# Expert weight streaming: unit loads split into three pieces, each with its own semaphore and slot release

A Trainium2 kernel in raw Bass, reviewed for correctness before it was run.

## The reference

~~~python
import math
import jax, jax.numpy as jnp
from jax import lax
import numpy as np
D_MODEL = 1024
BATCH = 1
SEQ = 512
DEPTH = 1
DEC_BATCH = 1
DEC_SEQ = 256
PAST_LEN = 128
SSM_EXPAND = 2
D_INNER = SSM_EXPAND * D_MODEL
SSM_HEAD_DIM = 64
SSM_HEADS = D_INNER // SSM_HEAD_DIM
SSM_GROUPS = 8
HEADS_PER_GROUP = SSM_HEADS // SSM_GROUPS
D_STATE = 128
CONV_K = 5
CHUNK = 128
CONV_CH = D_INNER + 2 * SSM_GROUPS * D_STATE
DT_MIN = 1e-3
DT_MAX = 1e-1
POOL_WIDTH = D_MODEL
POOL_WINDOWS = (2, 4, 8, 16)
POOL_GROUPS = len(POOL_WINDOWS)
POOL_GROUP_DIM = POOL_WIDTH // POOL_GROUPS
N_EXPERTS = 16
CAPACITY_FACTOR = 2
EXPERT_FF = 2816
EPS = 1e-6
IN_COLS = D_INNER + CONV_CH + 2 * SSM_HEADS + POOL_WIDTH + 2 * D_MODEL
kernel_name = "hybrid_ssd_pool_ec_encoder"
def rms_norm(x, w):
    xf = x.astype(jnp.float32)
    y = xf * lax.rsqrt(jnp.mean(xf * xf, axis=-1, keepdims=True) + EPS)
    return (y * w.astype(jnp.float32)).astype(x.dtype)
def grouped_rms_norm(y, w):
    b, l, d = y.shape
    yf = y.astype(jnp.float32).reshape(b, l, SSM_GROUPS, d // SSM_GROUPS)
    yf = yf * lax.rsqrt(jnp.mean(yf * yf, axis=-1, keepdims=True) + EPS)
    return (yf.reshape(b, l, d) * w.astype(jnp.float32)).astype(y.dtype)
def centred_dwconv(u, w, b):
    pad = CONV_K // 2
    y = lax.conv_general_dilated(
        u, w[:, None, :].astype(u.dtype), window_strides=(1,), padding=[(pad, pad)],
        dimension_numbers=("NWC", "WIO", "NWC"), feature_group_count=u.shape[-1])
    return y + b.astype(u.dtype)
def ssd_scan(xh, dt, a, bm, cm):
    bsz, seq, _, p = xh.shape
    nc = seq // CHUNK
    g, r, n = SSM_GROUPS, HEADS_PER_GROUP, D_STATE
    xdt = (xh.astype(jnp.float32) * dt[..., None]).reshape(bsz, nc, CHUNK, g, r, p)
    acum = jnp.cumsum((dt * a).reshape(bsz, nc, CHUNK, g, r), axis=2)
    bc = bm.astype(jnp.float32).reshape(bsz, nc, CHUNK, g, n)
    cc = cm.astype(jnp.float32).reshape(bsz, nc, CHUNK, g, n)
    seg = acum[:, :, :, None] - acum[:, :, None, :]
    lower = jnp.tril(jnp.ones((CHUNK, CHUNK), dtype=bool))[:, :, None, None]
    decay = jnp.exp(jnp.where(lower, seg, -jnp.inf))
    cb = jnp.einsum("bclgn,bcsgn->bclsg", cc, bc)
    y_diag = jnp.einsum("bclsgr,bcsgrp->bclgrp", cb[..., None] * decay, xdt)
    d_end = jnp.exp(acum[:, :, -1:] - acum)
    d_chunk = jnp.exp(acum[:, :, -1])
    d_start = jnp.exp(acum)
    def step(state, inp):
        x_c, b_c, c_c, de_c, dc_c, ds_c = inp
        y_off = jnp.einsum("blgn,bgrpn,blgr->blgrp", c_c, state, ds_c)
        new_state = state * dc_c[..., None, None] + jnp.einsum("blgn,blgr,blgrp->bgrpn", b_c, de_c, x_c)
        return new_state, y_off
    xs = (jnp.moveaxis(xdt, 1, 0), jnp.moveaxis(bc, 1, 0), jnp.moveaxis(cc, 1, 0),
          jnp.moveaxis(d_end, 1, 0), jnp.moveaxis(d_chunk, 1, 0), jnp.moveaxis(d_start, 1, 0))
    init = jnp.zeros((bsz, g, r, p, n), jnp.float32)
    _, y_off = lax.scan(step, init, xs)
    y = y_diag + jnp.moveaxis(y_off, 0, 1)
    return y.reshape(bsz, seq, SSM_HEADS, p)
def ssd_branch(z, xbc, dt_f_raw, dt_b_raw, conv_w, conv_b, dt_bias_f, dt_bias_b,
               a_log_f, a_log_b, d_skip, ssm_norm_w, w_ssm_out):
    bsz, seq, _ = z.shape
    xbc = jax.nn.silu(centred_dwconv(xbc, conv_w, conv_b))
    xs, bm, cm = jnp.split(xbc, [D_INNER, D_INNER + SSM_GROUPS * D_STATE], axis=-1)
    xh = xs.reshape(bsz, seq, SSM_HEADS, SSM_HEAD_DIM)
    bm = bm.reshape(bsz, seq, SSM_GROUPS, D_STATE)
    cm = cm.reshape(bsz, seq, SSM_GROUPS, D_STATE)
    dt_f = jax.nn.softplus(dt_f_raw.astype(jnp.float32) + dt_bias_f.astype(jnp.float32))
    dt_b = jax.nn.softplus(dt_b_raw.astype(jnp.float32) + dt_bias_b.astype(jnp.float32))
    a_f = -jnp.exp(a_log_f.astype(jnp.float32))
    a_b = -jnp.exp(a_log_b.astype(jnp.float32))
    y_f = ssd_scan(xh, dt_f, a_f, bm, cm)
    flip = lambda t: jnp.flip(t, axis=1)
    y_b = flip(ssd_scan(flip(xh), flip(dt_b), a_b, flip(bm), flip(cm)))
    y = y_f + y_b + xh.astype(jnp.float32) * d_skip.astype(jnp.float32)[:, None]
    y = y.reshape(bsz, seq, D_INNER).astype(z.dtype)
    y = grouped_rms_norm(y * jax.nn.silu(z), ssm_norm_w)
    return y @ w_ssm_out
def pool_branch(u, w_pool, pool_scale):
    bsz, seq, _ = u.shape
    uf = u.astype(jnp.float32).reshape(bsz, seq, POOL_GROUPS, POOL_GROUP_DIM)
    csum = jnp.concatenate([jnp.zeros((bsz, 1, POOL_GROUPS, POOL_GROUP_DIM), jnp.float32),
                            jnp.cumsum(uf, axis=1)], axis=1)
    pos = jnp.arange(seq)
    outs = []
    for gi, win in enumerate(POOL_WINDOWS):
        lo = win // 2
        hi = win - lo
        start = jnp.clip(pos - lo, 0, seq)
        end = jnp.clip(pos + hi, 0, seq)
        cg = csum[:, :, gi]
        cnt = (end - start).astype(jnp.float32)[None, :, None]
        outs.append((cg[:, end] - cg[:, start]) / cnt - uf[:, :, gi])
    pooled = jnp.stack(outs, axis=2).astype(u.dtype)
    mixed = jnp.einsum("blgc,gcd->blgd", pooled, w_pool)
    return mixed.reshape(bsz, seq, POOL_WIDTH) * pool_scale
def expert_choice_ffn(h, w_router, w_gate, w_up, w_down):
    bsz, seq, d = h.shape
    t = h.reshape(bsz * seq, d)
    n_tok = bsz * seq
    cap = CAPACITY_FACTOR * n_tok // N_EXPERTS
    probs = jax.nn.softmax(t.astype(jnp.float32) @ w_router.astype(jnp.float32), axis=-1)
    aff, idx = lax.top_k(probs.T, cap)
    xe = t[idx]
    hid = jax.nn.silu(jnp.einsum("ecd,edf->ecf", xe, w_gate)) * jnp.einsum("ecd,edf->ecf", xe, w_up)
    ye = jnp.einsum("ecf,efd->ecd", hid, w_down) * aff[..., None].astype(h.dtype)
    out = jnp.zeros_like(t).at[idx.reshape(-1)].add(ye.reshape(-1, d))
    return out.reshape(bsz, seq, d)
def encoder_layer(x, norm_mix_w, w_in, conv_w, conv_b, dt_bias_f, dt_bias_b, a_log_f, a_log_b,
                  d_skip, ssm_norm_w, w_ssm_out, w_pool, pool_scale, w_o, norm_ffn_w,
                  w_router, w_gate, w_up, w_down):
    h = rms_norm(x, norm_mix_w)
    proj = h @ w_in
    o1 = D_INNER
    o2 = o1 + CONV_CH
    o3 = o2 + SSM_HEADS
    o4 = o3 + SSM_HEADS
    o5 = o4 + POOL_WIDTH
    o6 = o5 + D_MODEL
    z, xbc, dt_f, dt_b, u_pool, g_a, g_b = jnp.split(proj, [o1, o2, o3, o4, o5, o6], axis=-1)
    y_a = ssd_branch(z, xbc, dt_f, dt_b, conv_w, conv_b, dt_bias_f, dt_bias_b,
                     a_log_f, a_log_b, d_skip, ssm_norm_w, w_ssm_out)
    y_b = pool_branch(u_pool, w_pool, pool_scale)
    merged = jax.nn.sigmoid(g_a) * y_a + jax.nn.sigmoid(g_b) * y_b
    x = x + merged @ w_o
    x = x + expert_choice_ffn(rms_norm(x, norm_ffn_w), w_router, w_gate, w_up, w_down)
    return x
def setup_inputs(seed: int = 0) -> dict:
    key = jax.random.key(seed)
    ks = jax.random.split(key, 24)
    f32 = jnp.float32
    def nrm(k, shape, scale):
        return jax.random.normal(k, shape, f32) * scale
    x_prompt = nrm(ks[0], (BATCH, SEQ, D_MODEL), 1.0)
    x_sample = nrm(ks[1], (DEC_BATCH, DEC_SEQ, D_MODEL), 1.0)
    norm_mix_w = 1.0 + nrm(ks[2], (DEPTH, D_MODEL), 0.02)
    w_in = nrm(ks[3], (DEPTH, D_MODEL, IN_COLS), D_MODEL ** -0.5)
    conv_w = nrm(ks[4], (DEPTH, CONV_K, CONV_CH), CONV_K ** -0.5)
    conv_b = nrm(ks[5], (DEPTH, CONV_CH), 0.02)
    dt_init = jnp.exp(jax.random.uniform(ks[6], (2, DEPTH, SSM_HEADS), f32,
                                         math.log(DT_MIN), math.log(DT_MAX)))
    dt_bias = dt_init + jnp.log(-jnp.expm1(-dt_init))
    a_log = jnp.log(jax.random.uniform(ks[7], (2, DEPTH, SSM_HEADS), f32, 1.0, 16.0))
    d_skip = 1.0 + nrm(ks[8], (DEPTH, SSM_HEADS), 0.1)
    ssm_norm_w = 1.0 + nrm(ks[9], (DEPTH, D_INNER), 0.02)
    w_ssm_out = nrm(ks[10], (DEPTH, D_INNER, D_MODEL), D_INNER ** -0.5)
    w_pool = nrm(ks[11], (DEPTH, POOL_GROUPS, POOL_GROUP_DIM, POOL_GROUP_DIM), POOL_GROUP_DIM ** -0.5)
    pool_scale = 1.0 + nrm(ks[12], (DEPTH, POOL_WIDTH), 0.02)
    w_o = nrm(ks[13], (DEPTH, D_MODEL, D_MODEL), D_MODEL ** -0.5)
    norm_ffn_w = 1.0 + nrm(ks[14], (DEPTH, D_MODEL), 0.02)
    w_router = nrm(ks[15], (DEPTH, D_MODEL, N_EXPERTS), D_MODEL ** -0.5)
    w_gate = nrm(ks[16], (DEPTH, N_EXPERTS, D_MODEL, EXPERT_FF), D_MODEL ** -0.5)
    w_up = nrm(ks[17], (DEPTH, N_EXPERTS, D_MODEL, EXPERT_FF), D_MODEL ** -0.5)
    w_down = nrm(ks[18], (DEPTH, N_EXPERTS, EXPERT_FF, D_MODEL), EXPERT_FF ** -0.5)
    norm_final_w = 1.0 + nrm(ks[19], (D_MODEL,), 0.02)
    return {
        "x_prompt": x_prompt, "x_sample": x_sample,
        "norm_mix_w": norm_mix_w, "w_in": w_in, "conv_w": conv_w, "conv_b": conv_b,
        "dt_bias_f": dt_bias[0], "dt_bias_b": dt_bias[1],
        "a_log_f": a_log[0], "a_log_b": a_log[1], "d_skip": d_skip,
        "ssm_norm_w": ssm_norm_w, "w_ssm_out": w_ssm_out,
        "w_pool": w_pool, "pool_scale": pool_scale, "w_o": w_o,
        "norm_ffn_w": norm_ffn_w, "w_router": w_router,
        "w_gate": w_gate, "w_up": w_up, "w_down": w_down,
        "norm_final_w": norm_final_w,
    }
def reference(x_prompt, x_sample, norm_mix_w, w_in, conv_w, conv_b, dt_bias_f, dt_bias_b,
              a_log_f, a_log_b, d_skip, ssm_norm_w, w_ssm_out, w_pool, pool_scale, w_o,
              norm_ffn_w, w_router, w_gate, w_up, w_down, norm_final_w):
    def trunk(x):
        for i in range(DEPTH):
            x = encoder_layer(x, norm_mix_w[i], w_in[i], conv_w[i], conv_b[i],
                              dt_bias_f[i], dt_bias_b[i], a_log_f[i], a_log_b[i], d_skip[i],
                              ssm_norm_w[i], w_ssm_out[i], w_pool[i], pool_scale[i], w_o[i],
                              norm_ffn_w[i], w_router[i], w_gate[i], w_up[i], w_down[i])
        return rms_norm(x, norm_final_w)
    y_prompt = trunk(x_prompt)
    y_sample = trunk(x_sample)
    return (y_prompt, y_sample)
_drawn_inputs = setup_inputs
def setup_inputs(seed=0):
    import zlib
    import numpy as np
    out = dict(_drawn_inputs(seed))
    spreads = {}
    factors = {'conv_b': 2.965,
     'ssm_norm_w': 4.114,
     'pool_scale': 4.732,
     'norm_ffn_w': 3.979,
     'norm_final_w': 2.836}
    for name, (base, spread) in spreads.items():
        noise = np.random.default_rng([zlib.crc32(name.encode()), seed]).standard_normal(out[name].shape)
        drawn = base * np.exp(spread * noise) if base else spread * noise
        out[name] = __import__('jax').numpy.asarray(drawn.astype(out[name].dtype))
    for name, factor in factors.items():
        out[name] = (out[name] * factor).astype(out[name].dtype)
    return out
~~~

## The kernel before

This version passed the check below.

Parts that the change does not touch are left out, as marked.

~~~python
from contextlib import ExitStack
import concourse.bass as bass
from concourse import mybir
F32 = mybir.dt.float32
F32R = mybir.dt.float32r
I32 = mybir.dt.int32
ALU = mybir.AluOpType
ACT = mybir.ActivationFunctionType
AX_X = mybir.AxisListType.X
SP, Pool, Activation, PE, DVE = (mybir.EngineType.SP, mybir.EngineType.Pool, mybir.EngineType.Activation,
                                 mybir.EngineType.PE, mybir.EngineType.DVE)
P = 128
D = 1024
KD = D // P
SEQS = (512, 256)
T = sum(SEQS)
NT = T // P
NTP = SEQS[0] // P
G = 8
H = 4
HD = 64
GW = H * HD
NH = 2 * G * H
TAPS = 5
CONV_IN = 2 + SEQS[0] + 4 + SEQS[1] + 2
CONV_OUT = CONV_IN - (TAPS - 1)
PARTS = 4 * 3 + NT
NQ = 4
WINDOWS = (2, 4, 8, 16)
PB = 8
POOL_IN = PB + SEQS[0] + 2 * PB + SEQS[1] + PB
E = 16
CAPS = tuple(2 * s // E for s in SEQS)
SLOTS = sum(CAPS)
FT = 2816 // P
UNITS = (2,) * 5 + (1,) + (2,) * 5 + (1,)
NU = len(UNITS)
RAW = 3
UT = max(UNITS)
TURN_AT = 5
UW = UT * P * (2 * KD + KD)
EPS = 1e-6
ACUM, DT, DTDE, DS, DC = range(5)
LOG_TERMS = 9
DEC = 3
STATE_STEPS = ((0, 3), (1, 2), (2, 1), (4, 5))
STATE_FROM = (None, 0, 1, None)
FWD_STATE = {1: 0, 2: 1, 3: 2, 5: 3}
BWD_STATE = {2: 0, 1: 1, 0: 2, 4: 3}
# ... lines 50 to 66 left out
class Alloc:
# ... lines 68 to 71 left out
    def sb(self, name, shape, dt=F32):
        return self.ctx.enter_context(self.nc.sbuf_tensor(name, shape, dt))
    def ps(self, name, shape):
        return self.ctx.enter_context(self.nc.psum_tensor(name, shape, F32))
    def sem(self, name):
        if self.clear:
            self.taken.append(self.nc.alloc_semaphore(name))
            return self.taken[-1]
        return self.ctx.enter_context(self.nc.semaphore(name))
    def sems(self, *names):
        return [self.sem(n) for n in names]
def prepare(nc, A, cst, h_hi, h_lo, head_tab, acs):
    with ExitStack() as ctx:
# ... lines 85 to 142 left out
        def _(act):
# ... lines 144 to 161 left out
            for d, src in enumerate((p_bc, p_T)):
                act.wait_ge(s_cumT, d + 1)
                act.activation(acT[:, d].rearrange("r c l -> r (c l)"), src[0:G * H, 0:T], ACT.Copy).then_inc(s_copy, 1)
            act.wait_ge(s_de, 1)
            act.activation(v[:], v[:], ACT.Exp).then_inc(s_act, 1)
# ... lines 167 to 243 left out
def mixer(nc, A, cst, h_hi, h_lo, head_tab, acs, ys):
    with ExitStack() as ctx:
# ... lines 246 to 299 left out
        def _(sp):
            sp.dma_start(conv_tab[:], A["conv_tab"]).then_inc(m_par, 16)
            sp.dma_start(skip_tab[:], A["d_skip"]).then_inc(m_par, 16)
            def load(g, m):
                if not (is0(g) and m < 2):
                    sp.wait_ge(s_wl, 6 * g + (m - 1))
                src = A["w_x"][bass.ds(g, 1), m].rearrange("g p n -> p (g n)")
                sp.dma_start(raw[:, m % 2], src).then_inc(s_raw[m % 2], 16)
            for m in range(6):
                load(0, m)
# ... lines 310 to 357 left out
        def _(act):
            def high(g, m):
                act.wait_ge(s_raw[m % 2], 48 * g + 16 * (m // 2 + 1))
                if not is0(g) or m in (2, 3):
                    act.wait_ge(s_proj, 6 * g + (m - 3 if m < 2 else m - 1 if m < 4 else 0))
                act.activation(unit(g, m, 0), raw[:, m % 2], ACT.Copy).then_inc(s_wh, 1)
            def to_pad(g, j):
                act.wait_ge(s_proj, 6 * g + (j + 1))
# ... lines 366 to 375 left out
            def tanh_z(g, j):
                lo, hi = (0, NTP) if j == 4 else (NTP, NT)
                act.wait_ge(s_proj, 6 * g + (j + 1))
                if not is0(g):
                    act.wait_ge(s_yz, 6 * g + (hi - NT))
                act.activation(zs[:, lo:hi, :].rearrange("p c w -> p (c w)"), pp[j % 2][:, 0:(hi - lo) * GW],
                               ACT.Tanh, scale=0.5).then_inc(s_zt, 1)
# ... lines 383 to 480 left out
        def _(pe):
            def project(g, n):
                j, part = divmod(n, 3) if n < 12 else ((4, n - 12) if n < 16 else (5, n - 16))
                last = part == (2, 2, 2, 2, 3, 1)[j]
                if part == 0:
                    if j >= 2:
                        pe.wait_ge(s_pad, 4 * g + (j - 1))
                    elif not is0(g):
                        pe.wait_ge(s_zs, 2 * g + (j - 1))
                    pe.wait_ge(s_wl, 6 * g + min(j + 1, 5) + (j >= 4))
                if j < 4:
                    n0, n1 = (SEQS[0], T) if last else (0, SEQS[0])
# ... lines 493 to 581 left out
        def _(dve):
            def low(g, m):
                dve.wait_ge(s_wh, 6 * g + (m + 1))
                dve.tensor_tensor(unit(g, m, 1), raw[:, m % 2], unit(g, m, 0).bitcast(F32), ALU.subtract)\
                   .then_inc(s_wl, 1)
            def conv(g, j):
                if j == 0 and not is0(g):
# ... lines 589 to 655 left out
            N_YCS = sum(2 + (c in FWD_STATE) + (c in BWD_STATE) - 1 for c in range(NT))
# ... lines 657 to 746 left out
def ssm_out(nc, A, ys, ya):
    with ExitStack() as ctx:
        a = Alloc(nc, ctx)
        y_raw = a.sb("y_raw", [P, 2, 2, T])
        y_hi, y_lo = (a.sb(n, [P, 2 * G, T], F32R) for n in ("y_hi", "y_lo"))
        raw = a.sb("ws_raw", [P, 2, KD * P])
        w_hi, w_lo = (a.sb(n, [P, 2, KD * P], F32R) for n in ("ws_hi", "ws_lo"))
        nw = a.sb("nw", [P, 2 * G])
        po = [a.ps(f"po{i}", [P, 1024]) for i in range(2)]
        m_nw, s_yh, s_yl, s_wh, s_wl, s_use, s_ev = a.sems(
            "o_nw", "o_yh", "o_yl", "o_wh", "o_wl", "o_use", "o_ev")
        s_y = a.sems("o_y0", "o_y1")
        s_raw = a.sems("o_raw0", "o_raw1")
        block = ctx.enter_context(nc.Block())
        @block.gpsimd
# ... lines 762 to 767 left out
        def _(sp):
            sp.dma_start(nw[:], A["ssm_norm"]).then_inc(m_nw, 16)
            with loop(nc, SP, 0, KD) as i:
                for half in range(2):
                    sp.wait_ge(s_wl, 2 * i + (half + 1))
                    src = A["w_s"][bass.ds(2 * i + half, 1)].rearrange("u p n -> p (u n)")
                    sp.dma_start(raw[:, half], src).then_inc(s_raw[half], 16)
        @block.scalar
        def _(act):
            def high(i):
                for half in range(2):
                    act.wait_ge(s_raw[half], 16 * i + 16)
                    act.wait_ge(s_use, 2 * i + (half + 1))
                    act.activation(w_hi[:, half], raw[:, half], ACT.Copy).then_inc(s_wh, 1)
            def tile(i, s, last=False):
                if not last:
# ... lines 784 to 801 left out
        def _(dve):
            def low(i):
                for half in range(2):
                    dve.wait_ge(s_wh, 2 * i + (half + 1))
                    dve.tensor_tensor(w_lo[:, half], raw[:, half], w_hi[:, half].bitcast(F32), ALU.subtract)\
                       .then_inc(s_wl, 1)
            dve.sem_inc(s_wl, 2)
            low(0)
            for g in range(G):
# ... lines 811 to 819 left out
        def _(pe):
            pe.sem_inc(s_use, 2)
            with loop(nc, PE, 0, KD // 2) as it:
                for s in range(2):
                    i = 2 * it + s
                    pe.wait_ge(s_ev, i + 1)
                    for half in range(2):
                        pe.wait_ge(s_wl, 2 * i + (half + 3))
                        for k in range(KD):
                            kk = half * KD + k
# ... lines 830 to 835 left out
def gates(nc, A, h_hi, h_lo, ya, m_hi, m_lo):
    with ExitStack() as ctx:
        a = Alloc(nc, ctx)
        raw = a.sb("wg_raw", [P, 2, KD * P])
        w_hi, w_lo = (a.sb(n, [P, 2, KD * P], F32R) for n in ("wg_hi", "wg_lo"))
        pscale = a.sb("pscale", [P, KD])
# ... lines 842 to 849 left out
        m_ps, m_ic = a.sems("q_ps", "q_ic")
        s_raw = a.sems("q_raw0", "q_raw1")
        s_wh, s_wl, s_mm, s_ev, s_zero, s_win, s_cnt, s_pool, s_ph, s_pl = a.sems(
            "q_wh", "q_wl", "q_mm", "q_ev", "q_zero", "q_win", "q_cnt", "q_pool", "q_ph", "q_pl")
        s_half, s_ga, s_gb, s_m, s_mh, s_ml = a.sems("q_half", "q_ga", "q_gb", "q_m", "q_mh", "q_ml")
        U, GA, MX, GB = range(4)
        ORDER = ((U, 0), (U, 1), (GA, 0), (GA, 1), (GB, 0), (MX, 0), (MX, 1), (GB, 1))
        NUN = 7
        MAP = 5
        TOTAL = NQ * NUN
        def products(m):
            q, j = divmod(m, NUN)
            return 8 * q + j + (2 if j >= MAP else 1)
        def width(m):
            return 4 * P if m % NUN == MAP else KD * P
        block = ctx.enter_context(nc.Block())
        @block.sync
        def _(sp):
            sp.dma_start(pscale[:], A["pool_scale"]).then_inc(m_ps, 16)
            for m in range(TOTAL):
                q, j = divmod(m, NUN)
                if m >= 2:
                    sp.wait_ge(s_wl, m - 1)
                src = A["w_p"][q] if j == MAP else A["w_g"][q, j if j < MAP else j - 1]
                sp.dma_start(raw[:, m % 2, 0:width(m)], src).then_inc(s_raw[m % 2], 16)
                if j == 1:
                    if q:
# ... lines 877 to 879 left out
        def _(pe):
# ... lines 881 to 892 left out
            for q in range(NQ):
                for kind, i in ORDER:
                    pe.wait_ge(s_wl, m + 1)
                    if kind == MX:
                        if i == 0:
# ... lines 898 to 905 left out
        def _(act):
            def high(m):
                if m >= TOTAL:
                    return
                act.wait_ge(s_raw[m % 2], 16 * (m // 2 + 1))
                if m >= 2:
                    act.wait_ge(s_mm, products(m - 2))
                act.activation(w_hi[:, m % 2, 0:width(m)], raw[:, m % 2, 0:width(m)], ACT.Copy).then_inc(s_wh, 1)
            def take(q, kind, i):
                n = 8 * q + ORDER.index((kind, i))
                act.wait_ge(s_mm, n + 1)
                src = pq[n % 4]
                if kind == U:
                    act.activation(up[:, i, PB:PB + SEQS[0]], src[:, 0:SEQS[0]], ACT.Copy)
                    ins = act.activation(up[:, i, 3 * PB + SEQS[0]:3 * PB + T], src[:, SEQS[0]:T], ACT.Copy)
                elif kind == MX:
                    ins = act.activation(mx[:, i, :], src[:, 0:T], ACT.Copy, scale=pscale[:, 2 * q + i:2 * q + i + 1])
                else:
                    ins = act.activation(tg[:, i, :], src[:, 0:T], ACT.Tanh, scale=0.5)
                ins.then_inc(s_ev, 1)
            def result(q):
# ... lines 927 to 961 left out
        def _(pool):
            pool.memset(up[:], 0.0).then_inc(s_zero, 1)
            done = 0
            for q in range(NQ):
                pool.wait_ge(s_ev, 8 * q + 2)
                if q:
                    pool.wait_ge(s_pool, q)
                src, length = up, POOL_IN
                for s in range(q + 1):
                    shift = 1 << s
                    length -= shift
                    dst = win[s % 2]
                    if s:
                        pool.wait_ge(s_win, done)
                    pool.tensor_tensor(dst[:, :, 0:length], src[:, :, 0:length], src[:, :, shift:shift + length],
                                       ALU.add).then_inc(s_win, 1)
                    done += 1
                    src = dst
        @block.vector
        def _(dve):
            def low(m):
                if m >= TOTAL:
                    return
                dve.wait_ge(s_wh, m + 1)
                dve.tensor_tensor(w_lo[:, m % 2, 0:width(m)], raw[:, m % 2, 0:width(m)],
                                  w_hi[:, m % 2, 0:width(m)].bitcast(F32), ALU.subtract).then_inc(s_wl, 1)
            def pool_in(q):
                dve.wait_ge(s_win, (q + 1) * (q + 2) // 2)
                dve.wait_ge(m_ic, 16 * (q + 1))
                if q:
                    dve.wait_ge(s_pl, q)
                src, half = win[q % 2], WINDOWS[q] // 2
                parts = ((0, SEQS[0], PB), (SEQS[0], T, 3 * PB))
                for lo, hi, border in parts:
                    n = hi - lo
                    ins = dve.tensor_tensor(pooled[:, :, lo:hi], src[:, :, lo + border - half:lo + border - half + n],
                                            icnt[:, lo:hi].unsqueeze(1).to_broadcast([P, 2, n]), ALU.mult)
                ins.then_inc(s_cnt, 1)
                dve.wait_ge(s_cnt, q + 1)
                for lo, hi, border in parts:
                    ins = dve.tensor_tensor(pooled[:, :, lo:hi], pooled[:, :, lo:hi],
                                            up[:, :, lo + border:hi + border], ALU.subtract)
                ins.then_inc(s_pool, 1)
            def split_pooled(q):
# ... lines 1006 to 1154 left out
                rs(pool.tensor_scalar(ssq[:, t:t + 1], ssq[:, t:t + 1], 1.0 / D, EPS, ALU.mult, ALU.add))
                rs(pool.tensor_tensor(rstd[:, t:t + 1], ssq[:, t:t + 1], neg_half[:, 0:1], ALU.pow))
        @block.vector
        def _(dve):
            def norm(t):
                dve.wait_ge(s_rs, 2 * t + 2)
                if t >= 2:
                    dve.wait_ge(s_t, t - 1)
                    dve.wait_ge(s_h2[t % 2], 16 * (t // 2))
                dve.scalar_tensor_tensor(out=hh[:, t % 2, :], in0=x2[:, t % 2, :], scalar=rstd[:, t:t + 1],
                                         in1=nffn[:], op0=ALU.mult, op1=ALU.mult).then_inc(s_h, 1)
            for k in range(KD):
                dve.wait_ge(s_woh, k + 1)
                dve.tensor_tensor(wo_lo[k], wo_raw[:, k], wo_hi[k].bitcast(F32), ALU.subtract)\
                   .then_inc(s_wol, 1)
            dve.wait_ge(m_c, 32)
            for t in range(NT):
                dve.wait_ge(s_x[t % 2], 16 * (t // 2 + 1))
                dve.wait_ge(s_o, t + 1)
                if t >= 2:
                    dve.wait_ge(s_xa[t % 2], 16 * (t // 2))
                    dve.wait_ge(s_sq, t - 1)
                    dve.wait_ge(s_h, t - 1)
                dve.tensor_tensor(x2[:, t % 2, :], p_o[t % 2][:], xin[:, t % 2, :], ALU.add).then_inc(s_x2, 1)
                norm(t)
            dve.wait_ge(s_l, NT)
            for t in range(NT):
                dve.tensor_reduce(mxl[:, t:t + 1], p_l[:, t * E:(t + 1) * E], AX_X, ALU.max, negate=True)\
                   .then_inc(s_mx, 1)
            dve.wait_ge(s_e, NT)
            dve.reciprocal(den[:], den[:]).then_inc(s_den, 1)
            dve.wait_ge(s_den, 1)
            dve.tensor_tensor(prob[:], prob[:], den[:].unsqueeze(2).to_broadcast([P, NT, E]), ALU.mult)
def load_unit(sp, A, raw, s_raw, e, u):
    w = UNITS[u] * P * 3 * KD
    at = sum(UNITS[:u]) * P * 3 * KD * P
    src = A["w_e"][bass.ds(e, 1), at:at + w * P].rearrange("e (p n) -> p (e n)", p=P)
    sp.dma_start(raw[:, u % RAW, 0:w], src).then_inc(s_raw[u % RAW], 16)
def choose(nc, A, cst, prob, raw, s_raw, idx, aff):
    with ExitStack() as ctx:
        a = Alloc(nc, ctx)
        ident = cst[0]
        ROWS = 32 + E
        pblk = a.sb("pblk", [P, NTP, ROWS])
        pt = a.sb("pt", [ROWS, SEQS[0]])
        work = a.sb("work", [ROWS, SEQS[0]])
        tops = a.sb("tops", [ROWS, CAPS[0] // 8, 8])
        thr, cap, above = (a.sb(n, [ROWS, 1]) for n in ("thr", "cap", "above"))
        gt, eq, rank, one = (a.sb(n, [ROWS, SEQS[0]]) for n in ("gt", "eq", "rank", "one"))
        posT = a.sb("posT", [P, NTP, ROWS])
        slot1 = a.sb("slot1", [P, CAPS[0]])
        tokid = a.sb("tokid", [P, NT])
        oh_p = a.sb("oh_p", [P, NTP, E, CAPS[0]])
        oh_s = a.sb("oh_s", [P, NT - NTP, E, CAPS[1]])
        pairs = a.sb("pairs", [P, NT, E, 2])
        p_s = a.ps("c_ps", [P, 512])
        p_t = a.ps("c_pt_", [P, 512])
        p_l = a.ps("c_pl", [P, 512])
        m_c, s_c, s_pb, s_pt, s_ch, s_pos, s_posT, s_oh, s_ia, s_init = a.sems(
            "c_m", "c_c", "c_pb", "c_pt", "c_ch", "c_pos", "c_posT", "c_oh", "c_ia", "c_init")
        block = ctx.enter_context(nc.Block())
        @block.sync
        def _(sp):
            sp.dma_start(slot1[:], A["slot1"].partition_broadcast(P)).then_inc(m_c, 16)
            sp.dma_start(tokid[:], A["tokid"]).then_inc(m_c, 16)
            for u in range(RAW):
                load_unit(sp, A, raw, s_raw, 0, u)
        @block.tensor
        def _(pe):
            pe.wait_ge(s_pb, 1)
            for b in range(NTP):
                mm = pe.transpose(p_s[0:ROWS, b * P:(b + 1) * P], pblk[:, b, :], ident[:])
            mm.then_inc(s_pt, 1)
            pe.wait_ge(s_pos, 1)
            for b in range(NTP):
                mm = pe.transpose(p_t[:, b * ROWS:(b + 1) * ROWS], rank[:, b * P:(b + 1) * P], ident[0:ROWS, 0:ROWS])
            mm.then_inc(s_posT, 1)
            pe.wait_ge(s_oh, 1)
            for e in range(E):
                for b in range(NTP):
                    pe.matmul(p_l[0:CAPS[0], 2 * e:2 * e + 2], oh_p[:, b, e, :], pairs[:, b, e, :],
                              start=(b == 0), stop=(b == NTP - 1))
                for b in range(NT - NTP):
                    mm = pe.matmul(p_l[CAPS[0]:SLOTS, 2 * e:2 * e + 2], oh_s[:, b, e, :], pairs[:, NTP + b, e, :],
                                   start=(b == 0), stop=(b == NT - NTP - 1))
            mm.then_inc(s_ia, 1)
        @block.gpsimd
        def _(pool):
            pool.memset(one[:], 1.0)
            pool.memset(pblk[:], -1.0)
            pool.memset(thr[:], 0.0)
            pool.memset(cap[:], float(CAPS[1])).then_inc(s_init, 1)
            pool.wait_ge(s_init, 1)
            pool.memset(cap[0:32], float(CAPS[0])).then_inc(s_init, 1)
        @block.vector
        def _(dve):
            ch = Steps(dve, s_ch)
            dve.wait_ge(m_c, 32)
            dve.wait_ge(s_init, 2)
            dve.tensor_copy(pblk[:, :, 0:E], prob[:, 0:NTP, :])
# ... lines 1255 to 1285 left out
            got = p_l[0:SLOTS, 0:2 * E].rearrange("p (e k) -> p e k", k=2)
            dve.tensor_copy(idx[:, 0:E], got[:, :, 0])
            dve.tensor_copy(idx[:, E:E + 1], got[:, 0:1, 0])
            dve.tensor_copy(aff[:], got[:, :, 1]).then_inc(s_c, 1)
            dve.wait_ge(s_c, 1)
def experts(nc, A, cst, raw, s_raw, h2, xa, idx, aff):
    with ExitStack() as ctx:
        a = Alloc(nc, ctx)
        ident = cst[0]
        wh = a.sb("wh", [P, 2, UW], F32R)
        wl = a.sb("wl", [P, 2, UW], F32R)
        idx_g = a.sb("idx_g", [SLOTS, 1], I32)
        idx_s = a.sb("idx_s", [SLOTS, 1], I32)
        aff_c = a.sb("aff_c", [SLOTS, 1])
        xe = a.sb("xe", [SLOTS, D])
        xh = a.sb("xh", [P, 2, KD * SLOTS], F32R)
        xl = a.sb("xl", [P, 2, KD * SLOTS], F32R)
        tg = a.sb("tg", [SLOTS, 2, UT * P])
        hid = a.sb("hid", [SLOTS, 2, UT * P])
        hh = a.sb("hid_hi", [P, 2, UT * SLOTS], F32R)
        hl = a.sb("hid_lo", [P, 2, UT * SLOTS], F32R)
        ye = a.sb("ye", [SLOTS, D])
        p_gu = [a.ps(f"p_gu{i}", [P, 512]) for i in range(2)]
        p_h = [a.ps(f"p_h{i}", [P, 512]) for i in range(2)]
        p_x = a.ps("p_x", [P, 1024])
        p_y = a.ps("p_y", [P, 1024])
        s_wh, s_wl, s_gu, s_dn, s_hid, s_t, s_hl, s_xl, s_ye, s_free = a.sems(
            "e_wh", "e_wl", "e_gu", "e_dn", "e_hid", "e_t", "e_hl", "e_xl", "e_ye", "e_free")
        s_tg, s_sg, s_hh, s_ig, s_is, s_g, s_xt, s_xh, s_sc, s_aff = a.sems(
            "e_tg", "e_sg", "e_hh", "e_ig", "e_is", "e_g", "e_xt", "e_xh", "e_sc", "e_aff")
        s_go = a.sem("e_go")
        W0 = 3 * RAW
        DOWN = UT * P * 2 * KD
        def pieces(nt):
            gu, dn = nt * P * 2 * KD, nt * P * KD
            return ((0, gu // 2, 0), (gu // 2, gu, gu // 2), (gu, gu + dn, DOWN))
        def tiles(ap):
            return ap.rearrange("p (k s) -> p k s", k=KD)
        turned = p_x[:].rearrange("p (k s) -> p k s", k=KD)[:, :, 0:SLOTS]
        def following(e, u):
            return (e + 1, 0) if u == NU - 1 else (e, u + 1)
        block = ctx.enter_context(nc.Block())
        @block.sync
        def _(sp):
            def load(e, u):
                n = NU * e + u
                sp.wait_ge(s_wh, 3 * n + 3)
                sp.wait_ge(s_wl, 3 * n + 3)
                load_unit(sp, A, raw, s_raw, e, u)
            for u in range(RAW, NU):
                load(0, u)
            with loop(nc, SP, 1, E) as e:
                for u in range(NU):
                    load(e, u)
        @block.gpsimd
        def _(pool):
            def gather(e):
                pool.tensor_copy(idx_g[:], idx[:, bass.ds(e, 1)]).then_inc(s_ig, 1)
                pool.wait_ge(s_ig, e + 1)
                pool.sem_inc(s_go, 1)
                pool.indirect_dma_start(xe[:], None, h2, bass.IndirectOffsetOnAxis(ap=idx_g[:, 0:1], axis=0))\
                    .then_inc(s_g, 16)
            def scatter(e):
                pool.tensor_copy(idx_s[:], idx[:, bass.ds(e, 1)]).then_inc(s_is, 1)
                pool.wait_ge(s_is, e + 1)
                pool.wait_ge(s_ye, e + 2)
                pool.sem_inc(s_go, 1)
                pool.indirect_dma_start(xa, bass.IndirectOffsetOnAxis(ap=idx_s[:, 0:1], axis=0), ye[:], None,
                                        compute_op=ALU.add).then_inc(s_sc, 16)
                pool.wait_ge(s_sc, 16 * e + 16)
                pool.sem_inc(s_free, 1)
            pool.sem_inc(s_free, 1)
            gather(0)
            pool.wait_ge(s_xt, 1)
            gather(1)
            with loop(nc, Pool, 0, E - 2) as e:
                pool.wait_ge(s_xt, e + 2)
                gather(e + 2)
                scatter(e)
            scatter(E - 2)
            scatter(E - 1)
            pool.wait_ge(s_g, 16 * E)
        @block.scalar
        def _(act):
            def high(e, u, k):
                n = NU * e + u
                if k == 0:
                    act.wait_ge(s_raw[u % RAW], (16 * NU // RAW) * e + 16 * (u // RAW + 1))
                    act.wait_ge(s_gu, n + 1)
                if k == 2:
                    act.wait_ge(s_dn, n + 1)
                lo, hi, at = pieces(UNITS[u])[k]
                act.activation(wh[:, u % 2, at:at + hi - lo], raw[:, u % RAW, lo:hi], ACT.Copy).then_inc(s_wh, 1)
            def tokens(e, side):
                act.wait_ge(s_xt, e + 1)
                act.activation(tiles(xh[:, side, :]), turned, ACT.Copy).then_inc(s_xh, 1)
            def result(e):
                act.wait_ge(s_ye, e + 1)
                act.activation(aff_c[:], aff[:, bass.ds(e, 1)], ACT.Copy).then_inc(s_aff, 1)
                act.wait_ge(s_aff, e + 1)
                act.wait_ge(s_dn, NU * e + (NU + 2))
                act.wait_ge(s_free, e + 1)
                act.activation(ye[:], p_y[0:SLOTS, :], ACT.Copy, scale=aff_c[:]).then_inc(s_ye, 1)
            def unit(e, u, ahead=None, done=None):
                n = NU * e + u
                nt = UNITS[u]
                if ahead:
                    high(*ahead, 0)
                    high(*ahead, 1)
                act.wait_ge(s_gu, n + 3)
                act.wait_ge(s_hid, n + 1)
                act.activation(tg[:, u % 2, 0:nt * P], p_gu[u % 2][0:SLOTS, 0:nt * P], ACT.Tanh, scale=0.5)\
                   .then_inc(s_tg, 1)
                if ahead:
                    high(*ahead, 2)
                if done is not None:
                    result(done)
                act.wait_ge(s_t, n + 3)
                act.wait_ge(s_dn, n + 1)
                act.activation(hh[:, u % 2, 0:nt * SLOTS], p_h[u % 2][:, 0:nt * SLOTS], ACT.Copy)\
                   .then_inc(s_hh, 1)
            def expert(e, side, last):
                for u in range(1, NU):
                    unit(e, u, None if last and u == NU - 1 else following(e, u))
                    if u == TURN_AT and not last:
                        tokens(e + 1, 1 - side)
# ... lines 1412 to 1415 left out
            act.sem_inc(s_ye, 1)
            act.sem_inc(s_wh, W0)
            tokens(0, 0)
            for k in range(3):
# ... lines 1420 to 1427 left out
        def _(dve):
            def low(e, u, k):
                lo, hi, at = pieces(UNITS[u])[k]
                to = slice(at, at + hi - lo)
                dve.wait_ge(s_wh, 3 * (NU * e + u) + (W0 + k + 1))
                dve.tensor_tensor(wl[:, u % 2, to], raw[:, u % RAW, lo:hi], wh[:, u % 2, to].bitcast(F32),
                                  ALU.subtract).then_inc(s_wl, 1)
            def tokens(e, side):
                dve.wait_ge(s_xh, e + 1)
                dve.tensor_tensor(tiles(xl[:, side, :]), turned, tiles(xh[:, side, :].bitcast(F32)),
                                  ALU.subtract).then_inc(s_xl, 1)
            def unit(e, u, ahead=None):
                n = NU * e + u
                nt = UNITS[u]
                w = nt * P
                if ahead:
                    low(*ahead, 0)
# ... lines 1445 to 1456 left out
                dve.wait_ge(s_hh, n + 1)
                dve.tensor_tensor(hl[:, u % 2, 0:nt * SLOTS], p_h[u % 2][:, 0:nt * SLOTS],
                                  hh[:, u % 2, 0:nt * SLOTS].bitcast(F32), ALU.subtract).then_inc(s_hl, 1)
            def expert(e, side, last):
                for u in range(1, NU):
                    unit(e, u, None if last and u == NU - 1 else following(e, u))
                    if u == TURN_AT and not last:
                        tokens(e + 1, 1 - side)
                if not last:
                    unit(e + 1, 0, following(e + 1, 0))
            dve.sem_inc(s_wl, W0)
            dve.sem_inc(s_hid, 2)
            dve.sem_inc(s_hl, 2)
# ... lines 1470 to 1480 left out
        def _(pe):
            def gate_up(e, u, side, half):
                n = NU * e + u
                pe.wait_ge(s_wl, 3 * n + (W0 + half + 1))
                if half == 0:
                    pe.wait_ge(s_hid, n + 1)
                    if u == 0:
                        pe.wait_ge(s_xl, e + 2)
                w = 2 * UNITS[u] * P
                for k in range(half * KD // 2, (half + 1) * KD // 2):
                    for i, (xx, ww) in enumerate(((xh, wh), (xl, wh), (xh, wl))):
# ... lines 1492 to 1496 left out
            def turn(e, u):
                n = NU * e + u
                pe.wait_ge(s_hid, n + 3)
                pe.wait_ge(s_hl, n + 1)
                for i in range(UNITS[u]):
                    mm = pe.transpose(p_h[u % 2][:, i * SLOTS:(i + 1) * SLOTS], hid[:, u % 2, i * P:(i + 1) * P],
                                      ident[0:SLOTS, 0:SLOTS])
                mm.then_inc(s_t, 1)
            def down(e, u):
                n = NU * e + u
                nt = UNITS[u]
                if u == 0:
                    pe.wait_ge(s_ye, e + 1)
                pe.wait_ge(s_hl, n + 3)
                pe.wait_ge(s_wl, 3 * n + (W0 + 3))
                for i in range(nt):
                    for half in range(2):
                        for j, (hx, ww) in enumerate(((hh, wh), (hl, wh), (hh, wl))):
                            c0 = DOWN + i * D + half * 512
                            mm = pe.matmul(p_y[0:SLOTS, half * 512:(half + 1) * 512],
                                           hx[:, u % 2, i * SLOTS:(i + 1) * SLOTS], ww[:, u % 2, c0:c0 + 512],
                                           start=(u == 0 and i == 0 and j == 0),
                                           stop=(u == NU - 1 and i == nt - 1 and j == 2))
                mm.then_inc(s_dn, 1)
            def tokens(e):
# ... lines 1522 to 1527 left out
            def expert(e, side, last):
                for u in range(NU):
                    ahead = None if last and u == NU - 1 else following(e, u)
                    to = 1 - side if u == NU - 1 else side
                    if ahead:
                        gate_up(*ahead, to, 0)
# ... lines 1534 to 1588 left out
        def _(dve):
            dve.wait_ge(s_n, 16)
            for t in range(NT):
                dve.wait_ge(s_x[t], 16)
                dve.wait_ge(s_rs, 2 * t + 2)
                dve.scalar_tensor_tensor(out=o[:, t, :], in0=x[:, t, :], scalar=rstd[:, t:t + 1], in1=nfin[:],
                                         op0=ALU.mult, op1=ALU.mult).then_inc(s_o, 1)
def build(nc, A, outs):
    acs = nc.dram_tensor("acs", (G * 2 * H, T), F32).ap()
    ys = nc.dram_tensor("ys", (G, P, 2, T), F32).ap()
    h2 = nc.dram_tensor("h2", (T, D), F32).ap()
    xa = nc.dram_tensor("xa", (T, D), F32).ap()
    with ExitStack() as ctx:
        a = Alloc(nc, ctx)
        cst = [a.sb(n, [P, P]) for n in ("ident", "tri_f", "tri_b", "ones")] + [a.sb("neg_half", [P, NT])]
        idx = a.sb("idx", [SLOTS, E + 1], I32)
        aff = a.sb("aff", [SLOTS, E])
        prob = a.sb("prob", [P, NT, E])
        with ExitStack() as front:
            f = Alloc(nc, front)
            h_hi, h_lo = (f.sb(n, [P, KD, T], F32R) for n in ("h_hi", "h_lo"))
            with ExitStack() as ssd:
                head_tab = Alloc(nc, ssd).sb("head_tab", [P, G, 5, NT, 2 * H])
                prepare(nc, A, cst, h_hi, h_lo, head_tab, acs)
                mixer(nc, A, cst, h_hi, h_lo, head_tab, acs, ys)
            ya = f.sb("ya", [P, KD, T])
            ssm_out(nc, A, ys, ya)
            m_hi, m_lo = (f.sb(n, [P, KD, T], F32R) for n in ("m_hi", "m_lo"))
            gates(nc, A, h_hi, h_lo, ya, m_hi, m_lo)
            residual(nc, A, cst, h_hi, h_lo, ya, m_hi, m_lo, h2, xa, prob)
        with ExitStack() as late:
            l = Alloc(nc, late)
            raw = l.sb("raw", [P, RAW, UW])
            s_raw = l.sems(*[f"e_raw{i}" for i in range(RAW)])
            choose(nc, A, cst, prob, raw, s_raw, idx, aff)
            experts(nc, A, cst, raw, s_raw, h2, xa, idx, aff)
        final(nc, A, cst, xa, outs)
def kernel(**inputs):
    import numpy as np
    import concourse.bacc as _bacc
    from concourse import mybir as _mybir
    from concourse.bass_utils import run_bass_kernel_spmd as _run
    w = {k: np.asarray(v) for k, v in inputs.items()}
    x = np.concatenate([w["x_prompt"][0], w["x_sample"][0]])
    w_in = w["w_in"][0].reshape(KD, P, -1).transpose(1, 0, 2)
    di = G * GW
    o_x, o_B, o_C = di, 2 * di, 2 * di + G * P
    o_dt = o_C + G * P
    o_u, o_ga, o_gb = o_dt + NH, o_dt + NH + D, o_dt + NH + 2 * D
    z = w_in[:, :, :di].reshape(P, KD, G, GW)
    xs = w_in[:, :, o_x:o_B].reshape(P, KD, G, 2, P)
    b = w_in[:, :, o_B:o_C].reshape(P, KD, G, 1, P)
    c = w_in[:, :, o_C:o_dt].reshape(P, KD, G, 1, P)
    dtw = w_in[:, :, o_dt:o_u].reshape(P, KD, 2, G, H)
    pool_in = [w_in[:, :, o:o + D].reshape(P, KD, NQ, 2, P) for o in (o_u, o_ga, o_gb)]
    def by_head(f, bk):
        return np.stack([f, bk]).reshape(2, G, H).transpose(1, 0, 2).reshape(NH)
    taps = np.concatenate([w["conv_w"][0], w["conv_b"]])
    def tiles(a, off, n):
        return a[:, off:off + G * n * P].reshape(-1, G, n, P)
    cx, cb, cc = tiles(taps, 0, 2), tiles(taps, di, 1), tiles(taps, di + G * P, 1)
    conv_tab = np.concatenate([cx, cb, cc], axis=2).transpose(3, 1, 2, 0).reshape(P, G, -1)
    nw = w["ssm_norm_w"][0].reshape(G, 2, P).transpose(2, 0, 1)
    skip = np.broadcast_to(w["d_skip"][0].reshape(1, G, H), (P, G, H))
    gate = w["w_gate"][0].reshape(E, KD, P, FT, P)
    up = w["w_up"][0].reshape(E, KD, P, FT, P)
    down = w["w_down"][0].reshape(E, FT, P, D)
    w_e = np.empty((E, P * FT * P * 3 * KD), np.float32)
    t0 = at = 0
    for nt in UNITS:
        gu = np.stack([gate[:, :, :, t0:t0 + nt], up[:, :, :, t0:t0 + nt]], axis=3)
        gu = gu.transpose(0, 2, 1, 3, 4, 5).reshape(E, P, -1)
        dn = down[:, t0:t0 + nt].transpose(0, 2, 1, 3).reshape(E, P, -1)
        unit = np.concatenate([gu, dn], axis=2).reshape(E, -1)
        w_e[:, at:at + unit.shape[1]] = unit
        at += unit.shape[1]
        t0 += nt
    tri = np.tri(P, dtype=np.float32)
    counts = []
# ... lines 1668 to 1703 left out
    A = {k[3:]: nc.dram_tensor(k, v.shape, _mybir.dt.from_np(v.dtype), kind="ExternalInput").ap()
         for k, v in arrays.items()}
    outs = [nc.dram_tensor(f"out_{i}", (1, s, D), F32, kind="ExternalOutput").ap() for i, s in enumerate(SEQS)]
    build(nc, A, outs)
    r = _run(nc, [arrays], core_ids=[0])
    return tuple(r.results[0][f"out_{i}"] for i in range(len(SEQS)))
~~~

## The change

The expert phase streams each weight unit into one of three `raw` slots. Instead of one DMA per unit, the load is cut into the same three pieces that the hi/lo split already uses: two halves of gate/up and the down part. Each piece has its own arrival semaphore, so the scalar engine can start on the first half before the rest has landed. The sync engine can also refill a piece of a slot as soon as that piece has been split, which keeps the weight stream busier.

~~~diff
--- before.py
+++ after.py
@@ -1184,13 +1184,17 @@
             dve.wait_ge(s_e, NT)
             dve.reciprocal(den[:], den[:]).then_inc(s_den, 1)
             dve.wait_ge(s_den, 1)
             dve.tensor_tensor(prob[:], prob[:], den[:].unsqueeze(2).to_broadcast([P, NT, E]), ALU.mult)
-def load_unit(sp, A, raw, s_raw, e, u):
+def pieces(nt):
+    gu, dn = nt * P * 2 * KD, nt * P * KD
+    return ((0, gu // 2, 0), (gu // 2, gu, gu // 2), (gu, gu + dn, UT * P * 2 * KD))
+def load_piece(sp, A, raw, s_raw, e, u, k):
     w = UNITS[u] * P * 3 * KD
     at = sum(UNITS[:u]) * P * 3 * KD * P
+    lo, hi, _ = pieces(UNITS[u])[k]
     src = A["w_e"][bass.ds(e, 1), at:at + w * P].rearrange("e (p n) -> p (e n)", p=P)
-    sp.dma_start(raw[:, u % RAW, 0:w], src).then_inc(s_raw[u % RAW], 16)
+    sp.dma_start(raw[:, u % RAW, lo:hi], src[:, lo:hi]).then_inc(s_raw[u % RAW][k], 16)
 def choose(nc, A, cst, prob, raw, s_raw, idx, aff):
     with ExitStack() as ctx:
         a = Alloc(nc, ctx)
         ident = cst[0]
@@ -1217,9 +1221,10 @@
         def _(sp):
             sp.dma_start(slot1[:], A["slot1"].partition_broadcast(P)).then_inc(m_c, 16)
             sp.dma_start(tokid[:], A["tokid"]).then_inc(m_c, 16)
             for u in range(RAW):
-                load_unit(sp, A, raw, s_raw, 0, u)
+                for k in range(3):
+                    load_piece(sp, A, raw, s_raw, 0, u, k)
         @block.tensor
         def _(pe):
             pe.wait_ge(s_pb, 1)
             for b in range(NTP):
@@ -1315,11 +1320,8 @@
             "e_tg", "e_sg", "e_hh", "e_ig", "e_is", "e_g", "e_xt", "e_xh", "e_sc", "e_aff")
         s_go = a.sem("e_go")
         W0 = 3 * RAW
         DOWN = UT * P * 2 * KD
-        def pieces(nt):
-            gu, dn = nt * P * 2 * KD, nt * P * KD
-            return ((0, gu // 2, 0), (gu // 2, gu, gu // 2), (gu, gu + dn, DOWN))
         def tiles(ap):
             return ap.rearrange("p (k s) -> p k s", k=KD)
         turned = p_x[:].rearrange("p (k s) -> p k s", k=KD)[:, :, 0:SLOTS]
         def following(e, u):
@@ -1328,11 +1330,12 @@
         @block.sync
         def _(sp):
             def load(e, u):
                 n = NU * e + u
-                sp.wait_ge(s_wh, 3 * n + 3)
-                sp.wait_ge(s_wl, 3 * n + 3)
-                load_unit(sp, A, raw, s_raw, e, u)
+                for k in range(3):
+                    sp.wait_ge(s_wh, 3 * n + k + 1)
+                    sp.wait_ge(s_wl, 3 * n + k + 1)
+                    load_piece(sp, A, raw, s_raw, e, u, k)
             for u in range(RAW, NU):
                 load(0, u)
             with loop(nc, SP, 1, E) as e:
                 for u in range(NU):
@@ -1368,10 +1371,10 @@
         @block.scalar
         def _(act):
             def high(e, u, k):
                 n = NU * e + u
+                act.wait_ge(s_raw[u % RAW][k], (16 * NU // RAW) * e + 16 * (u // RAW + 1))
                 if k == 0:
-                    act.wait_ge(s_raw[u % RAW], (16 * NU // RAW) * e + 16 * (u // RAW + 1))
                     act.wait_ge(s_gu, n + 1)
                 if k == 2:
                     act.wait_ge(s_dn, n + 1)
                 lo, hi, at = pieces(UNITS[u])[k]
@@ -1618,9 +1621,9 @@
             residual(nc, A, cst, h_hi, h_lo, ya, m_hi, m_lo, h2, xa, prob)
         with ExitStack() as late:
             l = Alloc(nc, late)
             raw = l.sb("raw", [P, RAW, UW])
-            s_raw = l.sems(*[f"e_raw{i}" for i in range(RAW)])
+            s_raw = [l.sems(*[f"e_raw{i}_{k}" for k in range(3)]) for i in range(RAW)]
             choose(nc, A, cst, prob, raw, s_raw, idx, aff)
             experts(nc, A, cst, raw, s_raw, h2, xa, idx, aff)
         final(nc, A, cst, xa, outs)
 def kernel(**inputs):
~~~

## The check

The check is the build for the chip, then a run in the instruction-level simulator with its race detector on. The run must end, and the outputs must be finite and agree with the reference within bounds. The ways it can end:

A. it passes
B. a data race: two accesses to the same memory (SBUF, PSUM or DRAM) that nothing orders, a PSUM bank conflict among them
C. a semaphore race: a wait that different increments can meet, or an increment or clear that is not ordered with a wait and can change what the wait sees
D. deadlock or hang: instructions wait on each other for ever, whether the build finds the cycle, the simulator stops, or the run times out
E. NaN or inf turns up in an output or on the way
F. wrong values: finite, but they differ from the reference by more than the check allows
G. a read of memory that was never written or still holds another tile's data, or an access out of bounds
H. the build refuses the kernel: no space, an operand or instruction that the hardware rules do not allow, or a check of the builder such as low-precision accumulation
I. the chip stops the program with an error

## The review, before the run

**Arrival side.** `high` now waits `s_raw[u % RAW][k]` for `16 * NU // RAW * e + 16 * (u // RAW + 1)`, that is 64e + 16(u//3 + 1). Each (slot, piece) semaphore receives one +16 per unit, and four units per expert use a slot, so the counts agree over every trip. The next DMA on the same semaphore is issued only after `high` and `low` of the same piece three units earlier, so two loads never share a semaphore in flight. DVE reads `raw` only after `s_wh`, which follows the arrival wait. All of this is safe.

**Prologue.** `choose` issues nine piece loads for units 0 to 2 without waits into fresh slots. `W0 = 9` pre-increments `s_wh` and `s_wl`, so `load(0, 3)` piece 0 waits for 10, which is unit 0 piece 0. There is no circular wait: piece k of unit n needs only work on unit n-3.

**Shapes.** The source slice `src[:, lo:hi]` and the destination `raw[:, u % RAW, lo:hi]` have equal widths. The module-level `pieces` returns the same third offset (4096) as `DOWN`. Six extra semaphores should fit.

**Release side: the place that deserves the least trust.** The new wait is `sp.wait_ge(s_wl, 3 * n + k + 1)`, and likewise for `s_wh`. With the offset of 9 it means "piece k of unit n-3 has been split". That protects the bytes only if piece k covers the same columns in both units, or if the new piece k lies within old pieces 0 to k. `UNITS` is not uniform: units 5 and 11 hold one tile, and the other units in their slot (2 and 8) hold two.

- `pieces(2)`: columns 0:2048, 2048:4096, 4096:6144.
- `pieces(1)`: columns 0:1024, 1024:2048, 2048:3072.

Slot 2 receives units 2, 5, 8, 11, then unit 2 of the next expert.

Unit 5 over unit 2 (small over large) is safe. Its pieces lie in old pieces 0, 0 and 1, and the waits cover at least those.

Unit 8 over unit 5 (large over small) is not:

- Piece 0 writes 0:2048 after `s_wl >= 25`. Unit 5 piece 0 brings the count to 9 + 15 + 1 = 25. Unit 5 piece 1 lies in 1024:2048 and is released only at 26.
- Piece 1 writes 2048:4096 after 26. Unit 5 piece 2 lies in 2048:3072 and is released only at 27. Its `high(…, 2)` runs late, since it follows the tanh of the current unit and waits on `s_dn`.

No other wait orders them. SP's preceding load, unit 7, waits only for unit 4. SP wakes once DVE has finished `low` of unit 5 piece 0, while `low` of piece 1 is still to run. The DMA write into `raw[:, 2, 0:2048]` is therefore unordered with the DVE read of 1024:2048, and possibly with the ACT read. It is even unordered with unit 5's own piece 1 DMA, which now completes on a different semaphore.

The same happens for unit 2 of the next expert over unit 11. The old code waited for `3 * n + 3` before touching any part of the slot, so unequal cuts did no harm.

If timing were unlucky, hi and lo would be built from different weights. The race detector should stop the run first, in expert 0 when unit 8 is loaded.

**Other.** The `wh`/`wl` buffers keep their `s_gu` and `s_dn` guards, and the PSUM paths and arithmetic are untouched. Waiting for all pieces of unit n-3 that overlap the new piece would repair it, for instance by keeping `3 * n + 3` when the previous unit in the slot is smaller.

Chances: A 4%, B 89%, C 2%, D 1%, E 0.5%, F 2%, G 0.5%, H 1%, I 0%.
Forecast: B.

## The result

The version failed with a data race.

~~~text
RaceCondition: Single-core race (core 0)
WRITE(raw) without proper synchronization with prior op READ(raw) which is DVE instruction #1056, but this WRITE is only synchronized with DVE instructions through #1055. The current op is SDMA packets on HWDGE queue of SP (qSPDynamicHW) engines 0,1,2,3,4,5,6,7,8,9,10,11,12,13,14,15 (#164 on engine 0).
Prior Instruction I-8573 : DVE TensorTensor wait:S[e_wh]>=R[DVE_tmp_8570] out=[dt.float32r@wl_set+7168:[[12288, 128], [1, 1024]]] in=[dt.float32@raw_set+13312:[[18432, 128], [1, 1024]], dt.float32@wh_set+7168:[[12288, 128], [1, 1024]]] op=AluOpType.subtract  update:S[e_wl]++1
Current Instruction I-7143 :  SP DMACopy wait:S[e_wl]>=25 out=[dt.float32@raw_set+12288:[[18432, 128], [1, 2048]]] in=[dt.float32@in_w_e_set+5898240:[[6144, 128], [1, 2048]]] queue=qSPDynamicHW mode=Copy oob_is_err=True cce_op=AluOpType.bypass single_packet=False ant_dge_precooked=True  update:S[e_raw2_0]+=16
~~~

## The repair

A later version passed the same check. Against the failing version:

~~~diff
--- before.py
+++ after.py
@@ -1183,23 +1183,22 @@
                    .then_inc(s_mx, 1)
             dve.wait_ge(s_e, NT)
             dve.reciprocal(den[:], den[:]).then_inc(s_den, 1)
             dve.wait_ge(s_den, 1)
             dve.tensor_tensor(prob[:], prob[:], den[:].unsqueeze(2).to_broadcast([P, NT, E]), ALU.mult)
 def pieces(nt):
     gu, dn = nt * P * 2 * KD, nt * P * KD
     return ((0, gu // 2, 0), (gu // 2, gu, gu // 2), (gu, gu + dn, UT * P * 2 * KD))
 def load_piece(sp, A, raw, s_raw, e, u, k):
-    w = UNITS[u] * P * 3 * KD
-    at = sum(UNITS[:u]) * P * 3 * KD * P
     lo, hi, _ = pieces(UNITS[u])[k]
-    src = A["w_e"][bass.ds(e, 1), at:at + w * P].rearrange("e (p n) -> p (e n)", p=P)
-    sp.dma_start(raw[:, u % RAW, lo:hi], src[:, lo:hi]).then_inc(s_raw[u % RAW][k], 16)
+    at = (sum(UNITS[:u]) * P * 3 * KD + lo) * P
+    src = A["w_e"][bass.ds(e, 1), at:at + (hi - lo) * P].rearrange("e (p n) -> p (e n)", p=P)
+    sp.dma_start(raw[:, u % RAW, k, 0:hi - lo], src).then_inc(s_raw[u % RAW][k], 16)
 def choose(nc, A, cst, prob, raw, s_raw, idx, aff):
     with ExitStack() as ctx:
         a = Alloc(nc, ctx)
         ident = cst[0]
         ROWS = 32 + E
         pblk = a.sb("pblk", [P, NTP, ROWS])
         pt = a.sb("pt", [ROWS, SEQS[0]])
         work = a.sb("work", [ROWS, SEQS[0]])
         tops = a.sb("tops", [ROWS, CAPS[0] // 8, 8])
@@ -1372,19 +1371,19 @@
         def _(act):
             def high(e, u, k):
                 n = NU * e + u
                 act.wait_ge(s_raw[u % RAW][k], (16 * NU // RAW) * e + 16 * (u // RAW + 1))
                 if k == 0:
                     act.wait_ge(s_gu, n + 1)
                 if k == 2:
                     act.wait_ge(s_dn, n + 1)
                 lo, hi, at = pieces(UNITS[u])[k]
-                act.activation(wh[:, u % 2, at:at + hi - lo], raw[:, u % RAW, lo:hi], ACT.Copy).then_inc(s_wh, 1)
+                act.activation(wh[:, u % 2, at:at + hi - lo], raw[:, u % RAW, k, 0:hi - lo], ACT.Copy).then_inc(s_wh, 1)
             def tokens(e, side):
                 act.wait_ge(s_xt, e + 1)
                 act.activation(tiles(xh[:, side, :]), turned, ACT.Copy).then_inc(s_xh, 1)
             def result(e):
                 act.wait_ge(s_ye, e + 1)
                 act.activation(aff_c[:], aff[:, bass.ds(e, 1)], ACT.Copy).then_inc(s_aff, 1)
                 act.wait_ge(s_aff, e + 1)
                 act.wait_ge(s_dn, NU * e + (NU + 2))
                 act.wait_ge(s_free, e + 1)
@@ -1427,19 +1426,19 @@
                 expert(2 * pair + 1, 1, False)
             expert(E - 2, 0, False)
             expert(E - 1, 1, True)
         @block.vector
         def _(dve):
             def low(e, u, k):
                 lo, hi, at = pieces(UNITS[u])[k]
                 to = slice(at, at + hi - lo)
                 dve.wait_ge(s_wh, 3 * (NU * e + u) + (W0 + k + 1))
-                dve.tensor_tensor(wl[:, u % 2, to], raw[:, u % RAW, lo:hi], wh[:, u % 2, to].bitcast(F32),
+                dve.tensor_tensor(wl[:, u % 2, to], raw[:, u % RAW, k, 0:hi - lo], wh[:, u % 2, to].bitcast(F32),
                                   ALU.subtract).then_inc(s_wl, 1)
             def tokens(e, side):
                 dve.wait_ge(s_xh, e + 1)
                 dve.tensor_tensor(tiles(xl[:, side, :]), turned, tiles(xh[:, side, :].bitcast(F32)),
                                   ALU.subtract).then_inc(s_xl, 1)
             def unit(e, u, ahead=None):
                 n = NU * e + u
                 nt = UNITS[u]
                 w = nt * P
@@ -1615,19 +1614,19 @@
                 prepare(nc, A, cst, h_hi, h_lo, head_tab, acs)
                 mixer(nc, A, cst, h_hi, h_lo, head_tab, acs, ys)
             ya = f.sb("ya", [P, KD, T])
             ssm_out(nc, A, ys, ya)
             m_hi, m_lo = (f.sb(n, [P, KD, T], F32R) for n in ("m_hi", "m_lo"))
             gates(nc, A, h_hi, h_lo, ya, m_hi, m_lo)
             residual(nc, A, cst, h_hi, h_lo, ya, m_hi, m_lo, h2, xa, prob)
         with ExitStack() as late:
             l = Alloc(nc, late)
-            raw = l.sb("raw", [P, RAW, UW])
+            raw = l.sb("raw", [P, RAW, 3, UW // 3])
             s_raw = [l.sems(*[f"e_raw{i}_{k}" for k in range(3)]) for i in range(RAW)]
             choose(nc, A, cst, prob, raw, s_raw, idx, aff)
             experts(nc, A, cst, raw, s_raw, h2, xa, idx, aff)
         final(nc, A, cst, xa, outs)
 def kernel(**inputs):
     import numpy as np
     import concourse.bacc as _bacc
     from concourse import mybir as _mybir
     from concourse.bass_utils import run_bass_kernel_spmd as _run
@@ -1656,19 +1655,20 @@
     gate = w["w_gate"][0].reshape(E, KD, P, FT, P)
     up = w["w_up"][0].reshape(E, KD, P, FT, P)
     down = w["w_down"][0].reshape(E, FT, P, D)
     w_e = np.empty((E, P * FT * P * 3 * KD), np.float32)
     t0 = at = 0
     for nt in UNITS:
         gu = np.stack([gate[:, :, :, t0:t0 + nt], up[:, :, :, t0:t0 + nt]], axis=3)
         gu = gu.transpose(0, 2, 1, 3, 4, 5).reshape(E, P, -1)
         dn = down[:, t0:t0 + nt].transpose(0, 2, 1, 3).reshape(E, P, -1)
-        unit = np.concatenate([gu, dn], axis=2).reshape(E, -1)
+        half = gu.shape[2] // 2
+        unit = np.concatenate([a.reshape(E, -1) for a in (gu[:, :, :half], gu[:, :, half:], dn)], axis=1)
         w_e[:, at:at + unit.shape[1]] = unit
         at += unit.shape[1]
         t0 += nt
     tri = np.tri(P, dtype=np.float32)
     counts = []
     for win in WINDOWS:
         for s in SEQS:
             pos = np.arange(s)
             n = np.clip(pos + win - win // 2, 0, s) - np.clip(pos - win // 2, 0, s)
~~~

## Which parts matter

Each of these was run through the same check:

- only the part of the repair at lines 1192 to 1196 (from `w = UNITS[u] * P * 3 * KD`) of the failing version: was refused by the build ("IndexError: too many indices for AP: access pattern is 3-dimensional, but 4 were indexed /   line 1625, in build: choose(nc, A, cst, prob, raw, s_raw, idx, aff) /   line 1219, in choose: @block.sync")
- only the part of the repair at lines 1381 to 1381 (from `act.activation(wh[:, u % 2, at:at + hi - lo], raw[:, u % RAW, lo:hi], `) of the failing version: was refused by the build ("IndexError: too many indices for AP: access pattern is 3-dimensional, but 4 were indexed /   line 1627, in build: experts(nc, A, cst, raw, s_raw, h2, xa, idx, aff) /   line 1371, in experts: @block.scalar")
- only the part of the repair at lines 1436 to 1436 (from `dve.tensor_tensor(wl[:, u % 2, to], raw[:, u % RAW, lo:hi], wh[:, u % `) of the failing version: was refused by the build ("IndexError: too many indices for AP: access pattern is 3-dimensional, but 4 were indexed /   line 1627, in build: experts(nc, A, cst, raw, s_raw, h2, xa, idx, aff) /   line 1430, in experts: @block.vector")
- only the part of the repair at lines 1624 to 1624 (from `raw = l.sb("raw", [P, RAW, UW])`) of the failing version: was refused by the build ("IndexError: slice (Some(0), Some(2048), None) for dimension 2 is out of range [0, 3] for [128, 3, 3, 2048] /   line 1626, in build: choose(nc, A, cst, prob, raw, s_raw, idx, aff) /   line 1220, in choose: @block.sync")
- the repair without its part at lines 1192 to 1196 (from `w = UNITS[u] * P * 3 * KD`) of the failing version: was refused by the build ("IndexError: slice (Some(0), Some(2048), None) for dimension 2 is out of range [0, 3] for [128, 3, 3, 2048] /   line 1626, in build: choose(nc, A, cst, prob, raw, s_raw, idx, aff) /   line 1220, in choose: @block.sync")
- the repair without its part at lines 1381 to 1381 (from `act.activation(wh[:, u % 2, at:at + hi - lo], raw[:, u % RAW, lo:hi], `) of the failing version: was refused by the build ("IndexError: slice (Some(0), Some(2048), None) for dimension 2 is out of range [0, 3] for [128, 3, 3, 2048] /   line 1626, in build: experts(nc, A, cst, raw, s_raw, h2, xa, idx, aff) /   line 1370, in experts: @block.scalar")

## Why

**The cause.** The fault lies between two lines that use the same `k` for different bytes. In `load`, a refill of piece `k` of unit n waits for `sp.wait_ge(s_wh, 3 * n + k + 1)` and `sp.wait_ge(s_wl, 3 * n + k + 1)`. With `W0 = 3 * RAW` = 9 counted up front, that means "piece `k` of unit n-3 has been split". In `load_piece`, piece `k` goes to `raw[:, u % RAW, lo:hi]`, and `pieces(UNITS[u])` makes `lo` and `hi` depend on the size of the unit. A two-tile unit has pieces 0:2048, 2048:4096 and 4096:6144. A one-tile unit has 0:1024, 1024:2048 and 2048:3072.

**The message, decoded.**
- Each slot of `raw` has 6144 columns, so slot 2 starts at 12288. The write at `raw_set+12288`, 2048 wide, is piece 0 of a two-tile unit in slot 2.
- The source offset 5898240 is 15 · 128 · 24 · 128, and `sum(UNITS[:8])` is 15. The write is therefore unit 8 of expert 0. Its wait is 3 · 8 + 0 + 1 = 25, as printed.
- The read at `raw_set+13312`, 1024 wide, is slot 2, columns 1024:2048. That is piece 1 of the one-tile unit 5, the previous tenant of the slot. Its `low` raises `e_wl` to 9 + 15 + 2 = 26.

**Order of events.** `low` of unit 5 piece 0 raises `e_wl` to 25 and releases the refill. That refill overwrites 0:2048, while `low` of unit 5 piece 1, which reads 1024:2048, is ordered only by count 26. The tool says the same: the write is ordered through DVE instruction #1055, and the read is #1056.

The same arithmetic leaves unit 8 piece 1 (2048:4096, released at 26) unordered with unit 5 piece 2 (2048:3072, done at 27). Unit 2 of the next expert over unit 11 has the same defect. The run stopped before showing either. The old code waited for `3 * n + 3` before touching any part of a slot, so unequal cuts did no harm there.

**The repair.** `raw = l.sb("raw", [P, RAW, 3, UW // 3])` gives each piece index a fixed region of 2048 columns, which is the widest piece. The destination `raw[:, u % RAW, k, 0:hi - lo]` and the same index in `high` and `low` move all accesses to it. Piece `k` of any unit can now overlap only piece `k` of the other units in its slot; the last of these before it is the unit three before, which is exactly what the unchanged waits cover. This cures the race; no wait was loosened and nothing was hidden.

**What the part runs settle.** Each of the four listed parts alone, and the repair without the first or second of them, was refused by the build for a shape mismatch. They show that the declaration and its accesses must change together, and nothing about the race itself.

The new `at` in `load_piece` and the repacking of `unit` in `kernel` form a separate pair. They store each piece as one contiguous block in DRAM. The race is in SBUF, so by reading they are not needed: the old source `src[:, lo:hi]` with the new destination should serve (not run). The pair must stay together, since either half alone would load the wrong weights (not run).

Restoring `3 * n + 3` in both waits should also remove the race, at the price of the earlier refill (not run).

## On a chip

It could do harm on a chip: the refill may land while the DVE still reads the old piece, so `low` would subtract the old hi part from new weights and give wrong values without an error. That unsynchronised access to the same memory is a real hazard is stated in the Trainium skill, "Trainium Architecture — The Big Picture"; the missing order follows from the code. No run shows whether the timing would expose it.

## The review in hindsight

The review was right in letter, place and trip. The deciding step was to ask what bytes the new count protects: "That protects the bytes only if piece k covers the same columns in both units." It then put numbers to `pieces(2)` and `pieces(1)`, followed slot 2 through units 2, 5, 8 and 11, and tested both directions. It closed small over large as safe and found large over small open, with counts 25 and 26 that match the printed wait and the printed pair of instructions.

It also checked that the preceding load, unit 7, could not supply the missing order: its last wait is 24, which covers units 0 to 4 only. The suggested remedy, waiting for `3 * n + 3` where the previous unit in the slot is smaller, differs from the repair that was run and remains not run. No real flaw shows in the argument.

## What to carry to other kernels

When a wait for a whole buffer is split into waits per piece, write down the byte range of each piece for the old tenant and for the new one, and check that every overlap is covered by the count waited for. A matching piece index proves nothing if the cuts depend on a size that varies from trip to trip. Giving each piece index a fixed region sized for the widest case makes index and bytes agree; here that let the finer waits stand unchanged.
